# A change to a kernel

A Trainium2 kernel in raw Bass. Each change is traced through the code before it is run; then its result is given, and at the end why.

## The inputs

From the reference program:

~~~python
D_MODEL = 1024
BATCH = 1
SEQ = 1024
DEPTH = 1
N_META = 16
EPS = 1e-6
ATT_HEADS = 8
Q_LORA = 384
KV_LORA = 256
QK_NOPE = 128
QK_ROPE = 64
V_HEAD = 128
ROPE_THETA = 10000.0
ATT_WIDTH = ATT_HEADS * V_HEAD
Q_BLOCK = 128
SSM_HEADS = 16
SSM_HEAD_DIM = 64
SSM_WIDTH = SSM_HEADS * SSM_HEAD_DIM
SSM_GROUPS = 2
SSM_HEADS_PER_GROUP = SSM_HEADS // SSM_GROUPS
SSM_STATE = 128
CONV_K = 4
CHUNK = 128
CONV_DIM = SSM_WIDTH + 2 * SSM_GROUPS * SSM_STATE
MIX_WIDTH = ATT_WIDTH + SSM_WIDTH
D_FF = 4 * D_MODEL
IN_SPLITS = (Q_LORA, KV_LORA, QK_ROPE, SSM_WIDTH, CONV_DIM, SSM_HEADS)
IN_WIDTH = sum(IN_SPLITS)
IN_OFFSETS = tuple(int(v) for v in np.cumsum(IN_SPLITS)[:-1])
kernel_name = "hymba_mla_ssd_sandwich_layer"
_drawn_inputs = setup_inputs
def setup_inputs(seed: int = 0) -> dict:
    key = jax.random.key(seed)
    ks = jax.random.split(key, 24)
    f32 = jnp.float32
    def nrm(k, shape, fan_in):
        return jax.random.normal(k, shape, f32) * (fan_in ** -0.5)
    def gain(k, shape):
        return 1.0 + 0.05 * jax.random.normal(k, shape, f32)
    dt0 = jnp.exp(jax.random.uniform(ks[10], (DEPTH, SSM_HEADS), f32) * (jnp.log(0.1) - jnp.log(0.001)) + jnp.log(0.001))
    return {
        "x": jax.random.normal(ks[0], (BATCH, SEQ, D_MODEL), f32),
        "meta_tokens": jax.random.normal(ks[1], (N_META, D_MODEL), f32),
        "norm_mix_pre": gain(ks[2], (DEPTH, D_MODEL)),
        "w_in": nrm(ks[3], (DEPTH, D_MODEL, IN_WIDTH), D_MODEL),
        "q_a_norm": gain(ks[4], (DEPTH, Q_LORA)),
        "w_q_up": nrm(ks[5], (DEPTH, Q_LORA, ATT_HEADS * (QK_NOPE + QK_ROPE)), Q_LORA),
        "kv_a_norm": gain(ks[6], (DEPTH, KV_LORA)),
        "w_kv_up": nrm(ks[7], (DEPTH, KV_LORA, ATT_HEADS * (QK_NOPE + V_HEAD)), KV_LORA),
        "conv_w": nrm(ks[8], (DEPTH, CONV_K, CONV_DIM), CONV_K),
        "conv_b": 0.01 * jax.random.normal(ks[9], (DEPTH, CONV_DIM), f32),
        "dt_bias": dt0 + jnp.log(-jnp.expm1(-dt0)),
        "a_log": jnp.log(jax.random.uniform(ks[11], (DEPTH, SSM_HEADS), f32, 1.0, 16.0)),
        "d_skip": gain(ks[12], (DEPTH, SSM_HEADS)),
        "ssm_norm": gain(ks[13], (DEPTH, SSM_WIDTH)),
        "w_out": nrm(ks[14], (DEPTH, MIX_WIDTH, D_MODEL), MIX_WIDTH),
        "norm_mix_post": gain(ks[15], (DEPTH, D_MODEL)),
        "norm_mlp_pre": gain(ks[16], (DEPTH, D_MODEL)),
        "w_mlp_up": nrm(ks[17], (DEPTH, D_MODEL, D_FF), D_MODEL),
        "w_mlp_down": nrm(ks[18], (DEPTH, D_FF, D_MODEL), D_FF),
        "norm_mlp_post": gain(ks[19], (DEPTH, D_MODEL)),
    }
def setup_inputs(seed=0):
    import zlib
    import numpy as np
    out = dict(_drawn_inputs(seed))
    spreads = {}
    factors = {'q_a_norm': 8.0, 'kv_a_norm': 8.0, 'conv_b': 39.329, 'd_skip': 8.0, 'ssm_norm': 8.0}
    for name, (base, spread) in spreads.items():
        noise = np.random.default_rng([zlib.crc32(name.encode()), seed]).standard_normal(out[name].shape)
        drawn = base * np.exp(spread * noise) if base else spread * noise
        out[name] = __import__('jax').numpy.asarray(drawn.astype(out[name].dtype))
    for name, factor in factors.items():
        out[name] = (out[name] * factor).astype(out[name].dtype)
    return out
~~~

## The kernel

This version passes the check below. Parts that the changes do not touch are left out, as marked.

~~~python
import numpy as np
import concourse.bass as bass
from concourse import mybir
F32 = mybir.dt.float32
F32R = mybir.dt.float32r
BF16 = mybir.dt.bfloat16
ALU = mybir.AluOpType
ACT = mybir.ActivationFunctionType
AX = mybir.AxisListType
P = 128
D = 1024
SEQ = 1024
META = 16
POS = SEQ + META
KD = D // P
NT = SEQ // P
QL, KVL, ROPE, NOPE, VH = 384, 256, 64, 128, 128
HEADS = 8
# ... lines 19 to 25 left out
TC = [(0, 348), (348, 346), (694, 346)]
RING = 16
STAGES = 4
# ... lines 29 to 36 left out
    def renew(self, keep):
        self.nc.clear_and_free_semaphores([s for n, s in self.of.items() if n not in keep])
        self.of = {n: s for n, s in self.of.items() if n in keep}
        self.nc.all_engine_barrier()
# ... lines 41 to 43 left out
    def at(self, name, shape, dt, offset):
        size = (int(np.prod(shape[1:])) * mybir.dt.size(dt) + 31) // 32 * 32
        assert self.base + offset + size <= self.nc.sbuf_usable_end, (name, offset, size)
        return self.nc.alloc_sbuf_tensor_at(name, list(shape), dt, offset=self.base + offset), offset + size
# ... lines 48 to 54 left out
O_STAGE = O_RING + RING * 512 * 8
O_R = O_STAGE + STAGES * 512 * 4
O_DT = 212256
O_TABLES = O_DT - 3520
class K:
    pass
def setup(nc, io):
    k = K()
    k.nc, k.io, k.sem, m = nc, io, Sems(nc), Map(nc)
# ... lines 64 to 71 left out
    k.zero, o = m.at("zero", [P, 8], F32, o)
# ... lines 73 to 83 left out
    k.ps = nc.alloc_psum_tensor("ps", [P, 8, 512], F32)
    dr = lambda n, s, dt: nc.dram_tensor(n, s, dt, kind="Internal").ap()
# ... lines 86 to 88 left out
    pair = lambda n, s: [dr(n + "hi", s, F32), dr(n + "lo", s, F32)]
# ... lines 90 to 93 left out
    k.d_qr = pair("d_qr", (HEADS * ROPE, SEQ))
# ... lines 95 to 102 left out
def load_block(sp, k, fam, n, src):
# ... lines 104 to 106 left out
    sp.dma_start(k.stage[:, n % STAGES, 0:width], src).then_inc(k.sem(f"{fam}_landed{n % STAGES}"), 16)
def cut_block(pool, k, fam, n, width, turn=0, by_stages=0):
    pool.wait_ge(k.sem(f"{fam}_landed{n % STAGES}"), 16 * (n // STAGES + 1) + by_stages)
    src = k.stage[:, n % STAGES, 0:width]
    hi, lo = k.whi[:, n % RING, 0:width], k.wlo[:, n % RING, 0:width]
    pool.tensor_tensor(hi, src, k.zero[:, 0:1].broadcast_to([P, width]), ALU.add).then_inc(k.sem(fam + "_hi"), 1)
    pool.wait_ge(k.sem(fam + "_hi"), n + 1 + turn)
    pool.tensor_tensor(lo, src, hi.bitcast(F32), ALU.subtract).then_inc(k.sem(fam + "_cut"), 1)
def cut_hi(act, k, fam, n):
    act.wait_ge(k.sem(f"{fam}_landed{n % STAGES}"), 16 * (n // STAGES + 1))
    act.activation(k.whi[:, n % RING, :], k.stage[:, n % STAGES, :], ACT.Copy).then_inc(k.sem(fam + "_hi"), 1)
def cut_lo(dve, k, fam, n):
    dve.wait_ge(k.sem(fam + "_hi"), n + 1)
    dve.tensor_tensor(k.wlo[:, n % RING, :], k.stage[:, n % STAGES, :], k.whi[:, n % RING, :].bitcast(F32), ALU.subtract).then_inc(k.sem(fam + "_cut"), 1)
def head_weights(sp, k, h):
# ... lines 122 to 130 stand in the diff
        a, hi, lo = (x[:, :, :].rearrange("p a b -> p (a b)") for x in (src, *dst))
# ... lines 132 to 137 stand in the diff
    o = O_R
    for s in ("hi", "lo"):
        t, o = m.at("hT" + s, [P, KD, POS], F32R, o)
        k.hT.append(t)
# ... lines 142 to 147 left out
    win = io["w_in"][0]
    wqu = io["w_q_up"][0]
    cols = [(OFF_X, 512), (OFF_X + 512, 512), (OFF_X + 1024, 512), (0, QL), (OFF_KV, KVL + ROPE), (OFF_Z, 512), (OFF_Z + 512, 512)]
# ... lines 151 to 153 left out
    with nc.Block() as block:
        @block.sync
        def _(sp):
            sp.dma_start(k.ident[:, :], io["c_ident"]).then_inc(sem("c_in"), 16)
            sp.dma_start(cst[:, 0, :], io["c_tri"]).then_inc(sem("c_in"), 16)
# ... lines 159 to 175 left out
        def _(act):
            def square(t):
                rows = P if t < NT else META
# ... lines 179 to 202 left out
            act.wait_ge(sem("mt"), 1)
# ... lines 204 to 231 left out
            dve.tensor_tensor(mtmp[:, :, :], ps[:, 0, 0:P].rearrange("p (a b) -> p a b", a=KD), w, ALU.mult).then_inc(sem("mt"), 1)
            dve.wait_ge(sem("t_hi"), 2 * KD + 1)
            dve.wait_ge(sem("mt"), 1)
# ... lines 235 to 268 left out
def phase_project(k):
    nc, sem, m, ps, io, hT = k.nc, k.sem, k.map, k.ps, k.io, k.hT
# ... lines 271 to 281 left out
    o_top = o
# ... lines 283 to 291 left out
    kro, oc = m.at("kro", [P, NT + 1, P], F32, oc)
# ... lines 293 to 301 left out
    assert oc <= o_top
    k.da = []
    od = O_TABLES
    for s in ("hi", "lo"):
        t, od = m.at("da" + s, T9, F32R, od)
        k.da.append(t)
    k.acum, od = m.at("acum", T9, F32, od)
    k.ecum, od = m.at("ecum", T9, F32, od)
    k.dend, od = m.at("dend", T9, F32, od)
# ... lines 311 to 316 stand in the diff
    dtb, av = k.spare[:, P:P + SH], k.spare[:, P + SH:P + 2 * SH]
# ... lines 318 to 343 stand in the diff
        t, oh = m.at("qrT" + s, [P, 2, 4, P], F32R, oh)
        k.qrT.append(t)
    assert oh <= k.o_work
# ... lines 347 to 349 left out
    PASSES = ((0, 0), (0, 1), (1, 0))
    NW = NT + NT + 1
    KQ, KK = QL // P, KVL // P
# ... lines 353 to 365 left out
            eng.wait_ge(sem("kro_done"), 2)
# ... lines 367 to 380 left out
    with nc.Block() as block:
        @block.sync
        def _(sp):
# ... lines 384 to 399 left out
            for f in range(NX):
# ... lines 401 to 424 left out
                loads({4: 24, 5: 28, 8: 30, 9: 33, 10: 36}.get(f, 0))
# ... lines 426 to 430 left out
                if g == NT:
                    loads(nb + KQ)
# ... lines 433 to 438 stand in the diff
                    sp.dma_start(k.d_qr[i][:, P * t:P * t + P].rearrange("(a p) n -> p a n", p=P),
                                 k.qrT[i][:, t % 2, :, :].bitcast(F32)).then_inc(sem(f"qr_sent{t % 2}"), 16)
# ... lines 441 to 446 left out
        def _(pool):
            for n in range(AHEAD, nb + KQ):
                if n % 8 == 0 and n >= RING:
# ... lines 450 to 455 stand in the diff
        def _(pe):
            def turn_x(f, parts):
                pe.wait_ge(sem("xc_done"), f + 1)
                for part in parts:
                    bank = (6, 7, 6)[part]
# ... lines 461 to 467 left out
                    else:
                        for i in range(4):
                            c0 = META + P * (4 * part + i)
# ... lines 471 to 502 left out
            for t in range(NT + 1):
# ... lines 504 to 507 left out
                c0 = META + P * t if t < NT else 0
# ... lines 509 to 545 left out
            for n in range(13):
                bank = 4 + n % 4
                if n >= 4:
                    pe.wait_ge(sem("lat_lo"), n - 3)
                if n < 6:
                    pe.wait_ge(sem("cq_scaled"), NT)
# ... lines 552 to 558 stand in the diff
                        t = 4 * half + i
                        if n < 6:
                            src = cqs[:, t, P * (n // 2):P * (n // 2) + P]
                        elif n < 10:
                            kk = (n - 6) // 2
                            src = cks[:, t, P * kk:P * kk + P]
                        else:
                            src = kro[:, t, :]
                        mm = pe.transpose(ps[:, bank, P * i:P * i + P], src, k.ident[:, :])
                else:
                    for i in range(3):
                        src = cks[0:META, NT, P * i:P * i + P] if i < 2 else kro[0:META, NT, :]
                        mm = pe.transpose(ps[:, bank, META * i:META * i + META], src, k.ident[0:META, 0:META])
                mm.then_inc(sem("lat_turned"), 1)
            def turn_qr(t):
                for half in range(2):
                    pe.wait_ge(sem(f"qro_done{half}"), t + 1)
                if t < 2:
                    pe.wait_ge(sem("lat_lo"), 13)
# ... lines 578 to 582 left out
            pe.wait_ge(sem("lat_lo"), 13)
# ... lines 584 to 599 left out
        def _(act):
            def out_x(f, part):
                act.wait_ge(sem("x_turned"), 3 * f + part + 1)
                src = ps[:, 6, :].rearrange("p (a b) -> p a b", b=P) if part == 0 else ps[0:META, 6, 0:P]
                if f < KD:
                    if part == 0 and f >= 2:
                        act.wait_ge(sem(f"xt_sent{f % 2}"), 32 * (f // 2))
                    dst = xt[:, f % 2, 0:4, :] if part == 0 else xt[0:META, f % 2, NT, :]
# ... lines 608 to 639 left out
            for t in range(NW):
                if t < NT:
                    act.wait_ge(sem("cq_out"), t + 1)
                    rows, src = P, cqs[:, t, :]
                else:
                    act.wait_ge(sem("ck_out"), t - NT + 1)
                    rows = P if t < NW - 1 else META
                    src = cks[0:rows, t - NT, 0:KVL]
# ... lines 648 to 653 left out
            for g in range(2 * NT):
# ... lines 655 to 661 left out
                if g == 10:
                    act.wait_ge(sem("p_dt"), 1)
                    act.activation(flat9(k.da[0]), flat9(pb), ACT.Copy).then_inc(sem("p_da"), 1)
# ... lines 665 to 673 left out
            for n in range(13):
                act.wait_ge(sem("lat_turned"), n + 1)
                c0 = 512 * (n % 2)
                src = ps[:, 4 + n % 4, :]
                if n < 6:
                    act.activation(k.cqT[0][:, n // 2, c0:c0 + 512], src, ACT.Copy, scale=col(k, "qa", n // 2)).then_inc(sem("lat_hi"), 1)
                elif n < 10:
# ... lines 681 to 691 stand in the diff
                    act.wait_ge(sem(f"z_sent{t}"), 64)
                else:
                    for half in range(2):
                        act.wait_ge(sem(f"qro_done{half}"), t - 3)
                act.activation(zs[:, t % 4, :], ps[:, t % 4, :], ACT.Copy).then_inc(sem("qr_raw"), 1)
            for t in range(2):
                raw_qr(t)
            for t in range(NT):
# ... lines 700 to 704 left out
                act.activation(k.qrT[0][:, t % 2, :, :], ps[:, 4 + t % 2, :].rearrange("p (a b) -> p a b", b=P), ACT.Copy).then_inc(sem("qrT_hi"), 1)
        @block.vector
        def _(dve):
            dve.memset(pre[:, :, 0:4], 0.0).then_inc(sem("pad_set"), 1)
            dve.memset(ss[:, :], 1.0).then_inc(sem("stat_set"), 1)
            def out_x(f, parts):
# ... lines 711 to 715 left out
                for part in parts:
# ... lines 717 to 722 left out
                    if part < 2:
                        src = ps[:, 6 + part, :].rearrange("p (a b) -> p a b", b=P)
                        hi, lo = (x[:, 4 * part:4 * part + 4, :] for x in bt)
                    else:
                        src = ps[0:META, 6, 0:P]
                        hi, lo = (x[0:META, NT, :] for x in bt)
                    dve.tensor_tensor(lo, src, hi.bitcast(F32), ALU.subtract).then_inc(sem(name), 1)
            for f in range(NX):
# ... lines 731 to 740 left out
                for i in range(4):
                    w = col(k, "convw", 4 * f + i)
                    src = pre[:, f % 2, 1 + i:1 + i + POS]
# ... lines 744 to 749 left out
                if f >= KD:
# ... lines 751 to 753 left out
                    dve.tensor_tensor(fb[1][:, :], xc[:, f % 2, META:POS], fb[0][:, :].bitcast(F32), ALU.subtract).then_inc(sem("bc_lo"), 1)
            dve.wait_ge(sem("wdt_in"), 16)
            dve.wait_ge(sem("x_done"), NX)
            wd = [w[:, 0:KD, KVL + ROPE:KVL + ROPE + SH] for w in W]
            dve.tensor_copy(wd[0], wdt).then_inc(sem("wdt_cut"), 1)
            dve.wait_ge(sem("wdt_cut"), 1)
            dve.tensor_tensor(wd[1], wdt, wd[0].bitcast(F32), ALU.subtract).then_inc(sem("wdt_cut"), 1)
# ... lines 761 to 763 left out
                dve.wait_ge(sem(name), 32 * GROUPS)
            dve.wait_ge(sem("bc_sent"), 32 * 2 * GROUPS)
# ... lines 766 to 777 stand in the diff
                dve.tensor_copy(cks[0:rows, t, :], ps[0:rows, t % 4, 0:KVL + ROPE]).then_inc(sem("ck_raw"), 1)
                dve.tensor_copy(k.dt[0:rows, t, :], ps[0:rows, t % 4, KVL + ROPE:KVL + ROPE + SH]).then_inc(sem("ck_out"), 1)
            def tables(dve):
# ... lines 781 to 786 left out
                dve.tensor_tensor(raw, raw, dtb.unsqueeze(1).broadcast_to(T9), ALU.add).then_inc(sem("p_x"), 1)
# ... lines 788 to 790 left out
                dve.tensor_scalar(flat9(pa), flat9(pb), 1.0, None, ALU.add).then_inc(sem("p_w"), 1)
                dve.wait_ge(sem("p_ln"), 1)
                dve.tensor_scalar(flat9(pa), flat9(pa), -1.0, None, ALU.add).then_inc(d, 1)
# ... lines 794 to 796 left out
                dve.tensor_tensor(flat9(pa), flat9(pa), flat9(acum), ALU.add).then_inc(d, 1)
# ... lines 798 to 810 left out
                dve.tensor_tensor(flat9(da[1]), flat9(pb), flat9(da[0]).bitcast(F32), ALU.subtract).then_inc(sem("p_da"), 1)
# ... lines 812 to 815 left out
                dve.tensor_tensor(flat9(pa), flat9(pc), flat9(acum), ALU.subtract).then_inc(sem("p_diff"), 1)
            dve.wait_ge(sem("lat_sq"), NW)
            rsqrt_before(dve, k, v[:, 0:NT], ss[:, 0:NT], 1.0 / QL, "lat_v", 1)
            rsqrt_before(dve, k, v[:, NT:NW], ss[:, NT:NW], 1.0 / KVL, "lat_v", 2)
# ... lines 820 to 822 left out
            for t in range(NT + 1):
                rows = P if t < NT else META
                dve.tensor_scalar(cks[0:rows, t, 0:KVL], cks[0:rows, t, 0:KVL], r[0:rows, NT + t:NT + t + 1], None,
                                  ALU.mult).then_inc(sem("ck_scaled"), 1)
            dve.wait_ge(sem("rope_in"), 16)
            dve.wait_ge(sem("ck_out"), NT + 1)
            x1, x2 = cks[:, :, KVL:KVL + 32], cks[:, :, KVL + 32:KVL + 64]
# ... lines 830 to 835 stand in the diff
                src = ps[:, 4 + n % 4, :]
                if n == 12:
                    dve.wait_ge(sem("lat_turned"), 13)
                    w = k.par[:, PARAM["kva"]:PARAM["kva"] + 2].unsqueeze(2).broadcast_to([P, 2, META])
                    dve.tensor_tensor(mt[:, 0:2, :], ps[:, 4, 0:2 * META].rearrange("p (a b) -> p a b", a=2), w, ALU.mult).then_inc(sem("lat_mt"), 1)
                    dve.tensor_copy(mt[:, 2, :], ps[:, 4, 2 * META:3 * META]).then_inc(sem("lat_mt"), 1)
# ... lines 842 to 848 stand in the diff
                    hi, lo = (x[:, n // 2, c0:c0 + 512] for x in k.cqT)
                    w = col(k, "qa", n // 2)
                elif n < 10:
                    kk = (n - 6) // 2
# ... lines 853 to 860 stand in the diff
                if t >= 2:
                    dve.wait_ge(sem(f"qr_sent{t % 2}"), 32 * (t // 2))
                dve.tensor_tensor(k.qrT[1][:, t % 2, :, :], ps[:, 4 + t % 2, :].rearrange("p (a b) -> p a b", b=P), k.qrT[0][:, t % 2, :, :].bitcast(F32),
                                  ALU.subtract).then_inc(sem("qrT_lo"), 1)
# ... lines 865 to 869 left out
def rotate(dve, k, x1, x2, cos, sin, a, b, out1, out2, name, turn):
# ... lines 871 to 877 left out
    dve.tensor_tensor(out1, a, b, ALU.subtract).then_inc(k.sem(name + "_done"), 1)
# ... lines 879 to 882 left out
    dve.tensor_tensor(out2, a, b, ALU.add).then_inc(k.sem(name + "_done"), 1)
def wo_blocks(k):
    wo = k.io["w_out"][0]
    return [wo[D * part + P * kk:D * part + P * kk + P, 512 * c:512 * c + 512] for part in range(2) for c in range(2) for kk in range(KD)]
def phase_attend(k):
    nc, sem, m, ps, io = k.nc, k.sem, k.map, k.ps, k.io
    o = O_RING
    def pair(name, shape, o):
# ... lines 891 to 911 stand in the diff
    KQ, KK = QL // P, KVL // P
    PASSES = ((0, 0), (0, 1), (1, 0))
    width = lambda b: META + P * (b + 1)
    start = lambda b: 0 if b % 2 == 0 else 4 * 512 - width(b)
    TURN, OUT, PROJ = 4, 6, 7
    batches = [(b, p0, min(4, b + 2 - p0)) for b in range(NT) for p0 in range(0, b + 2, 4)]
    NB = len(batches)
    assert NB % 2 == 0
# ... lines 920 to 953 stand in the diff
                if left >= 1:
                    sp.wait_ge(sem("a_s"), NT * h + 1)
                    rotated(h + 1, 1 - u)
                for g in range(2):
                    outputs(h, g)
            for q in range(2):
                sp.wait_ge(sem(f"qr_sent{q}"), 32 * NT // 2)
# ... lines 961 to 976 stand in the diff
        @block.tensor
        def _(pe):
            def piece(h, u, n, first=False):
                if n in (0, 2):
                    pe.wait_ge(sem("a_cut"), 4 * h + 2 + n)
# ... lines 982 to 1012 stand in the diff
                if b >= 2 or not first:
                    pe.wait_ge(sem("a_exp"), NT * h + b - 1)
                cuts = sorted({s0, s0 + n} | {c for c in range(0, 2048, 512) if s0 < c < s0 + n})
                tiles = [(c - s0, d - s0) for c, d in zip(cuts[:-1], cuts[1:])][::-1]
                d0, d1 = n - P, n
                for i, (c0, c1) in enumerate(tiles):
                    if b == NT - 1 and i == len(tiles) - 1:
                        pe.wait_ge(sem("a_exp"), NT * h + b)
                    out = flat[:, s0 + c0:s0 + c1]
                    q = slice(P * b, P * b + P)
                    pe.matmul(out, qT[u][0][:, q], kT[u][0][:, c0:c1], start=True, stop=False)
                    lo, hi = max(c0, d0), min(c1, d1)
                    if lo < hi:
# ... lines 1026 to 1033 stand in the diff
                for i, (_, p0, np_) in of_block(b):
                    if i >= 2:
                        pe.wait_ge(sem("a_t_lo"), NB * h + i - 1)
                    for j in range(np_):
# ... lines 1038 to 1089 stand in the diff
                for i, (_, p0, np_) in of_block(b):
                    act.wait_ge(sem("a_t"), NB * h + i + 1)
                    act.activation(pT[0][:, p0:p0 + np_, P * (b % 4):P * (b % 4) + P],
                                   ps[:, TURN + i % 2, 0:P * np_].rearrange("p (a b) -> p a b", b=P), ACT.Copy).then_inc(sem("a_t_hi"), 1)
# ... lines 1094 to 1098 left out
            def out(h, g):
                act.wait_ge(sem("a_o"), 2 * h + g + 1)
                act.wait_ge(sem(f"a_sent{g}"), 32 * h + 1)
                act.activation(oT[0][:, g, :], ps[:, OUT, :], ACT.Copy).then_inc(sem("a_o_hi"), 1)
            def piece(h, u, n, bank=PROJ):
# ... lines 1104 to 1125 stand in the diff
                exp(0, b)
# ... lines 1127 to 1137 stand in the diff
        @block.vector
        def _(dve):
            dve.memset(bias[:, 0:1], 0.0).then_inc(sem("a_o_lo"), 1)
# ... lines 1141 to 1154 left out
            def low(h, b):
                for i, (_, p0, np_) in of_block(b):
                    dve.wait_ge(sem("a_t_hi"), NB * h + i + 1)
                    hi, lo = (x[:, p0:p0 + np_, P * (b % 4):P * (b % 4) + P] for x in pT)
                    dve.tensor_tensor(lo, ps[:, TURN + i % 2, 0:P * np_].rearrange("p (a b) -> p a b", b=P), hi.bitcast(F32),
                                      ALU.subtract).then_inc(sem("a_t_lo"), 1)
            def out(h, g):
                dve.wait_ge(sem("a_o_hi"), 2 * h + g + 1)
# ... lines 1163 to 1178 stand in the diff
                for b in range(3):
                    most(h + 1, b)
                    if b == 0:
                        normalise(h, NT - 1)
# ... lines 1183 to 1192 stand in the diff
                most(0, b)
                if b:
                    normalise(0, b - 1)
# ... lines 1196 to 1206 stand in the diff
            out(HEADS - 1, 1)
def phase_ssd(k):
    nc, sem, m, ps, io = k.nc, k.sem, k.map, k.ps, k.io
    o = O_R
    def pair(name, shape, o):
        a, o = m.at(name + "hi", shape, F32R, o)
        b, o = m.at(name + "lo", shape, F32R, o)
        return (a, b), o
    xs, o = m.at("s_x", [P, SSMW], F32, o)
    zs, o = m.at("s_z", [P, SSMW], F32, o)
    bT, o = pair("s_bT", [P, GROUPS, P], o)
    cT, o = pair("s_cT", [P, GROUPS, P], o)
# ... lines 1219 to 1244 left out
    PASSES = ((0, 0), (0, 1), (1, 0))
# ... lines 1246 to 1250 left out
    with nc.Block() as block:
        @block.sync
        def _(sp):
            rows = lambda a, t: a.rearrange("(t p) n -> t p n", p=P)[t]
# ... lines 1255 to 1681 left out
def phase_out(k):
    nc, sem, m, ps, io = k.nc, k.sem, k.map, k.ps, k.io
# ... lines 1684 to 1709 left out
    e_h, oh = m.at("e_h", [P, NT, D], F32, O_R)
    e_wrow, oh = m.at("e_wrow", [P, D], F32, oh)
    e_junk, oh = m.at("e_junk", [P, D], F32, oh)
    ss, v, s_, r, t1, bias = k.st
    W = (k.whi, k.wlo)
    PASSES = ((0, 0), (0, 1), (1, 0))
# ... lines 1716 to 1718 left out
    rows = lambda a, t: a.rearrange("(t p) n -> t p n", p=P)[t]
# ... lines 1720 to 1728 left out
    with nc.Block() as block:
# ... lines 1730 to 1941 left out
        def _(dve):
# ... lines 1943 to 1979 left out
            def add(g, n):
# ... lines 1981 to 2016 left out
            for t in range(NT):
                add(g, 2 * t)
                add(g, 2 * t + 1)
# ... lines 2020 to 2022 left out
                dve.scalar_tensor_tensor(acc[:, t, :], acc[:, t, :], r[:, t:t + 1], e_wrow[:, :], ALU.mult, ALU.mult).then_inc(sem("e_scaled"), 1)
def build(nc, io):
# ... lines 2025 to 2031 stand in the diff
_INS = ["x", "meta_tokens", "w_in", "w_q_up", "w_kv_up", "dt_bias", "a_log", "d_skip", "ssm_norm", "w_out",
        "norm_mix_post", "w_mlp_up", "w_mlp_down", "norm_mlp_post"]
def _constants():
    inv = np.float32(10000.0) ** (-np.arange(0, ROPE, 2, dtype=np.float32) / np.float32(ROPE))
    ang = np.arange(POS, dtype=np.float32)[:, None] * inv.astype(np.float32)[None, :]
    table = np.concatenate([np.cos(ang), np.sin(ang)], axis=1).astype(np.float32)
    rope = np.zeros((P, NT + 1, ROPE), np.float32)
    rope[:, :NT] = table[META:].reshape(NT, P, ROPE).transpose(1, 0, 2)
# ... lines 2040 to 2056 left out
def _declare(nc, arrays):
    io = {n: nc.dram_tensor(n, a.shape, mybir.dt.from_np(a.dtype), kind="ExternalInput").ap() for n, a in arrays.items()}
    io["out"] = nc.dram_tensor("out", (1, SEQ, D), F32, kind="ExternalOutput").ap()
# ... lines 2060 to 2068 left out
~~~

## The check

Each version is built for the chip and then run in the instruction-level simulator with its race detector on. The run must end, and the outputs must be finite and agree with the reference within bounds. A version can fail by a data race, a semaphore race, a deadlock, NaN or inf, wrong values, a read of memory that it has not written, or a refusal by the build. The simulator fills memory that was never written with NaN and refuses most reads of bytes that still belong to an earlier tile. The race detector takes semaphore waits and drains, with what follows from them, as order. Queue order serves between TensorE's matmuls and transposes, except in the row-tile case below; on another engine it does not order a compute instruction's write after an earlier compute instruction's read, whatever the distance. It also counts as data races, when nothing orders them, two engines on one PSUM bank and 32-partition quadrant, reads included; two matmuls from different row tiles of one tiling mode into one bank and quadrant; and two Pool instructions in which different Q7 cores both read or both write the same 16 partitions, the cores being counted from each operand's start partition. A wait on an engine's compute instruction covers its earlier compute instructions. Most reads of SBUF or PSUM bytes last written under another tensor's name are refused, padding included.

## Change 1, to the kernel above

~~~diff
--- before.py
+++ after.py
@@ -122,9 +122,13 @@
     wqh = k.io["w_q_up"][0].rearrange("(k p) (h c) -> h p k c", p=P, h=HEADS)
     wkh = k.io["w_kv_up"][0].rearrange("(k p) (h c) -> h p k c", p=P, h=HEADS)
     sp.dma_start(k.wq_f[:, :, :], wqh[h][:, :, 0:NOPE]).then_inc(k.sem("a_q_in"), 16)
-    sp.dma_start(k.wkv_f[:, :, :], wkh[h]).then_inc(k.sem("a_kv_in"), 16)
+    sp.dma_start(k.wk_f[:, :, :], wkh[h][:, :, 0:NOPE]).then_inc(k.sem("a_k_in"), 16)
+def pair_weights(sp, k, i):
+    for u in range(2):
+        src = k.io["w_kv_up"][0].rearrange("(k p) (g u c) -> u g p k c", p=P, g=HEADS // 2, u=2)[u]
+        sp.dma_start(k.wv_f[:, :, u, :], src[i][:, :, NOPE:NOPE + VH]).then_inc(k.sem("a_v_in"), 16)
 def cut_head(pool, k, h, used=None):
-    for n, (src, dst, name) in enumerate(((k.wq_f, k.wq, "a_q_in"), (k.wkv_f, k.wkv, "a_kv_in"))):
+    for n, (src, dst, name) in enumerate(((k.wq_f, k.wq, "a_q_in"), (k.wk_f, k.wk, "a_k_in"))):
         pool.wait_ge(k.sem(name), 16 * h + 16)
         if used:
             used(n)
@@ -132,6 +136,12 @@
         pool.tensor_tensor(hi, a, k.zero[:, 0:1].broadcast_to([P, a.shape[-1]]), ALU.add).then_inc(k.sem("a_cut"), 1)
         pool.wait_ge(k.sem("a_cut"), 4 * h + 2 * n + 1)
         pool.tensor_tensor(lo, a, hi.bitcast(F32), ALU.subtract).then_inc(k.sem("a_cut"), 1)
+def cut_pair(pool, k, i):
+    pool.wait_ge(k.sem("a_v_in"), 32 * i + 32)
+    a, hi, lo = (x[:, :, :, :].rearrange("p a u b -> p (a u b)") for x in (k.wv_f, *k.wv))
+    pool.tensor_tensor(hi, a, k.zero[:, 0:1].broadcast_to([P, a.shape[-1]]), ALU.add).then_inc(k.sem("a_v_cut"), 1)
+    pool.wait_ge(k.sem("a_v_cut"), 2 * i + 1)
+    pool.tensor_tensor(lo, a, hi.bitcast(F32), ALU.subtract).then_inc(k.sem("a_v_cut"), 1)
 def phase_norm(k):
     nc, sem, m, ps, io = k.nc, k.sem, k.map, k.ps, k.io
     k.hT = []
@@ -311,6 +321,7 @@
     k.cdec, od = m.at("cdec", T9, F32, od)
     k.dsk, od = m.at("dskip", [P, SH], F32, od)
     assert od <= O_DT
+    o_rope = o
     rope, o = m.at("rope", [P, NT + 1, ROPE], F32, o)
     assert o <= O_TABLES
     wdt = k.spare[:, 0:P].rearrange("p (k n) -> p k n", n=SH)
@@ -318,26 +329,31 @@
     o = O_DT
     k.dt, o = m.at("dt", [P, NT + 1, SH], F32, o)
     oh = O_R
-    k.cqT, k.ckT, k.krT, k.qrT = [], [], [], []
-    for lst, name, shape in ((k.cqT, "cqT", [P, QL // P, SEQ]), (k.ckT, "ckT", [P, KVL // P, POS]), (k.krT, "krT", [P, POS])):
+    k.cqT, k.ckT, k.qrT = [], [], []
+    for lst, name, shape in ((k.cqT, "cqT", [P, QL // P, SEQ]), (k.ckT, "ckT", [P, KVL // P, POS])):
         for s in ("hi", "lo"):
             t, oh = m.at(name + s, shape, F32R, oh)
             lst.append(t)
+    k.krT, oh = m.at("krT", [P, POS], F32R, oh)
     k.o_lat = oh
-    k.wq, k.wkv = [], []
+    k.wq, k.wk, k.wv = [], [], []
     ow = O_RING + 59648
     for s in ("hi", "lo"):
         t, ow = m.at("wq" + s, [P, QL // P, NOPE], F32R, ow)
         k.wq.append(t)
     k.wq_f, ow = m.at("wq_f", [P, QL // P, NOPE], F32, ow)
     assert ow <= O_STAGE
-    ow = O_R + 120192
+    ow = o_top
     k.o_wkv = ow
     for s in ("hi", "lo"):
-        t, ow = m.at("wkv" + s, [P, KVL // P, NOPE + VH], F32R, ow)
-        k.wkv.append(t)
-    k.wkv_f, ow = m.at("wkv_f", [P, KVL // P, NOPE + VH], F32, ow)
-    assert ow <= O_TABLES
+        t, ow = m.at("wk" + s, [P, KVL // P, NOPE], F32R, ow)
+        k.wk.append(t)
+    k.wk_f, ow = m.at("wk_f", [P, KVL // P, NOPE], F32, ow)
+    for s in ("hi", "lo"):
+        t, ow = m.at("wv" + s, [P, KVL // P, 2, VH], F32R, ow)
+        k.wv.append(t)
+    k.wv_f, ow = m.at("wv_f", [P, KVL // P, 2, VH], F32, ow)
+    assert ow <= o_rope
     mt, oh = m.at("mtmp2", [P, 3, META], F32, oh)
     qro, oh = m.at("qro", [P, 2, HEADS, ROPE], F32, oh)
     for s in ("hi", "lo"):
@@ -433,6 +449,7 @@
             for name in ("bt_sent", "btm_sent"):
                 sp.wait_ge(sem(name), 32 * GROUPS)
             head_weights(sp, k, 0)
+            pair_weights(sp, k, 0)
             for t in range(NT):
                 sp.wait_ge(sem("qrT_lo"), t + 1)
                 for i in range(2):
@@ -450,6 +467,7 @@
                     chunk_used(pool, n // 8 - 2)
                 cut_block(pool, k, "w", n, k.blocks[n].shape[-1] if n < nb else 512)
             cut_head(pool, k, 0)
+            cut_pair(pool, k, 0)
             for t in range(NT):
                 rotate_half(pool, t, 1, tc, td)
         @block.tensor
@@ -552,7 +570,7 @@
                 elif n < 10:
                     pe.wait_ge(sem("ck_scaled"), NT + 1)
                 else:
-                    pe.wait_ge(sem("kro_done"), 2)
+                    pe.wait_ge(sem("kro_done"), 3)
                 half = n % 2
                 if n < 12:
                     for i in range(4):
@@ -681,11 +699,11 @@
                     kk = (n - 6) // 2
                     act.activation(k.ckT[0][:, kk, META + c0:META + c0 + 512], src, ACT.Copy, scale=col(k, "kva", kk)).then_inc(sem("lat_hi"), 1)
                 elif n < 12:
-                    act.activation(k.krT[0][:, META + c0:META + c0 + 512], src, ACT.Copy).then_inc(sem("lat_hi"), 1)
+                    act.activation(k.krT[:, META + c0:META + c0 + 512], src, ACT.Copy).then_inc(sem("lat_hi"), 1)
                 else:
                     act.wait_ge(sem("lat_mt"), 2)
                     act.activation(k.ckT[0][:, :, 0:META], mt[:, 0:2, :], ACT.Copy).then_inc(sem("lat_hi"), 1)
-                    act.activation(k.krT[0][:, 0:META], mt[:, 2, :], ACT.Copy).then_inc(sem("lat_hi"), 1)
+                    act.activation(k.krT[:, 0:META], mt[:, 2, :], ACT.Copy).then_inc(sem("lat_hi"), 1)
             def raw_qr(t):
                 act.wait_ge(sem("qr_done"), t + 1)
                 if t < 4:
@@ -766,12 +784,11 @@
             for q in range(2):
                 dve.wait_ge(sem(f"xt_sent{q}"), 32 * KD // 2)
             dve.memset(cks[:, NT, :], 0.0).then_inc(sem("rest_set"), 1)
-            dve.memset(kro[:, :, ROPE:P], 0.0).then_inc(sem("rest_set"), 1)
             dve.memset(k.dt[:, NT, :], 0.0).then_inc(sem("rest_set"), 1)
             for t in range(NT):
                 dve.wait_ge(sem("cq_done"), t + 1)
                 dve.tensor_copy(cqs[:, t, :], ps[:, t % 4, 0:QL]).then_inc(sem("cq_out"), 1)
-            dve.wait_ge(sem("rest_set"), 3)
+            dve.wait_ge(sem("rest_set"), 2)
             for t in range(NT + 1):
                 rows = P if t < NT else META
                 dve.wait_ge(sem("ck_done"), t + 1)
@@ -830,6 +847,8 @@
             cos, sin = rope[:, :, 0:32], rope[:, :, 32:64]
             a3, b3 = ta[:, 0:288].rearrange("p (t c) -> p t c", c=32), tb[:, 0:288].rearrange("p (t c) -> p t c", c=32)
             rotate(dve, k, x1, x2, cos, sin, a3, b3, kro[:, :, 0:32], kro[:, :, 32:64], "kro", 0)
+            dve.wait_ge(sem("kro_done"), 2)
+            dve.tensor_copy(kro[:, :, ROPE:P], kro[:, :, 0:ROPE]).then_inc(sem("kro_done"), 1)
             tables(dve)
             for n in range(13):
                 c0 = 512 * (n % 2)
@@ -842,7 +861,8 @@
                     dve.wait_ge(sem("lat_hi"), 14)
                     dve.wait_ge(sem("lat_mt"), 2)
                     dve.tensor_tensor(k.ckT[1][:, :, 0:META], mt[:, 0:2, :], k.ckT[0][:, :, 0:META].bitcast(F32), ALU.subtract).then_inc(sem("lat_m"), 1)
-                    dve.tensor_tensor(k.krT[1][:, 0:META], mt[:, 2, :], k.krT[0][:, 0:META].bitcast(F32), ALU.subtract).then_inc(sem("lat_lo"), 1)
+                    low = k.krT[ROPE:P, 0:META]
+                    dve.tensor_tensor(low, mt[ROPE:P, 2, :], low.bitcast(F32), ALU.subtract).then_inc(sem("lat_lo"), 1)
                     continue
                 dve.wait_ge(sem("lat_hi"), n + 1)
                 if n < 6:
@@ -853,8 +873,8 @@
                     hi, lo = (x[:, kk, META + c0:META + c0 + 512] for x in k.ckT)
                     w = col(k, "kva", kk)
                 else:
-                    hi, lo = (x[:, META + c0:META + c0 + 512] for x in k.krT)
-                    w = 1.0
+                    hi = lo = k.krT[ROPE:P, META + c0:META + c0 + 512]
+                    src, w = ps[ROPE:P, 4 + n % 4, :], 1.0
                 dve.scalar_tensor_tensor(lo, src, w, hi.bitcast(F32), ALU.mult, ALU.subtract).then_inc(sem("lat_lo"), 1)
             def low_qr(t):
                 dve.wait_ge(sem("qrT_hi"), t + 1)
@@ -891,21 +911,22 @@
         a, o = m.at(name + "hi", shape, F32R, o)
         b, o = m.at(name + "lo", shape, F32R, o)
         return (a, b), o
-    kT, v, qT, qr = {}, {}, {}, {}
+    kT, qT, qr = {}, {}, {}
     for u in range(2):
         kT[u], o = pair(f"kT{u}", [P, POS], o)
-        v[u], o = pair(f"v{u}", [P, NT + 1, VH], o)
         qT[u], o = pair(f"qT{u}", [P, SEQ], o)
         if u == 0:
-            qr[u], o = pair(f"qr{u}", [ROPE, SEQ], o)
+            qr[0], o = pair("qr0", [P, SEQ], o)
+            both, o = m.at("v", [P, 2, 2, NT + 1, VH], F32R, o)
+            v = [both[:, :, x, :, :] for x in range(2)]
     assert o <= O_RING + 59648
     o = k.o_lat
     pT, o = pair("pT", [P, NT + 1, 512], o)
     oT, o = pair("oT", [P, 2, 512], o)
     prob, o = m.at("prob", [P, 4, POS], F32, o)
-    qr[1], o = pair("qr1", [ROPE, SEQ], o)
+    qr[1], o = pair("qr1", [P, SEQ], o)
     assert o <= k.o_wkv
-    wq, wkv = k.wq, k.wkv
+    wq, wk, wv = k.wq, k.wk, k.wv
     k.wo_blocks = wo_blocks(k)
     mx, nb, sm, rs, bias = k.st[0], k.st[1], k.st[2], k.st[3], k.st[4]
     flat = ps[:, :, :].rearrange("p a b -> p (a b)")
@@ -920,34 +941,38 @@
     first_batch = [next(i for i, x in enumerate(batches) if x[0] == b) for b in range(NT)]
     def of_block(b):
         return [(i, x) for i, x in enumerate(batches) if x[0] == b]
-    FIRST_BANKS = (7, 6, 5, 4, 2, 1, 7)
+    FIRST_BANKS = (7, 6, 5, 4, 2)
     def evacs(n, u, bank=PROJ):
         pbank = ps[:, bank, :]
         if n < 2:
             return [(pbank, [x[:, 512 * n:512 * n + 512] for x in qT[u]])]
-        if n < 5:
-            c0, w = TC[n - 2]
-            e = [(ps[:, bank, 0:w], [x[:, c0:c0 + w] for x in kT[u]])]
-            if n == 4:
-                e.append((ps[0:META, bank, w:w + VH], [x[0:META, NT, :] for x in v[u]]))
-            return e
-        q = n - 5
-        return [(pbank.rearrange("p (a b) -> p a b", b=VH), [x[:, 4 * q:4 * q + 4, :] for x in v[u]])]
-    PIECES = 7
-    NE = 8
-    before = [n + (n > 4) for n in range(PIECES + 1)]
+        c0, w = TC[n - 2]
+        return [(ps[:, bank, 0:w], [x[:, c0:c0 + w] for x in kT[u]])]
+    def evac_v(n):
+        if n == VPIECES - 1:
+            return ps[0:META, OUT, 0:2 * VH].rearrange("p (u c) -> p u c", u=2), [x[0:META, :, NT, :] for x in v]
+        return ps[:, OUT, :].rearrange("p (t u c) -> p t u c", t=2, u=2), [x[:, :, 2 * n:2 * n + 2, :].rearrange("p u t c -> p t u c") for x in v]
+    PIECES = 5
+    NE = PIECES
+    VPIECES = 5
+    V_AT = {3: (0, 1), 4: (2, 3), 5: (4,)}
     with nc.Block() as block:
         @block.sync
         def _(sp):
             def rotated(h, u):
                 for i in range(2):
-                    sp.dma_start(qr[u][i][:, :].bitcast(F32), k.d_qr[i].rearrange("(h c) t -> h c t", c=ROPE)[h]).then_inc(sem("a_qr_in"), 16)
+                    for c in range(2):
+                        sp.dma_start(qr[u][i][ROPE * c:ROPE * c + ROPE, :].bitcast(F32),
+                                     k.d_qr[i].rearrange("(h c) t -> h c t", c=ROPE)[h]).then_inc(sem("a_qr_in"), 16)
             def outputs(h, g):
                 sp.wait_ge(sem("a_o_lo"), 2 * h + g + 2)
                 for i in range(2):
                     sp.dma_start(k.d_att[i].rearrange("(h c) t -> h c t", c=VH)[h][:, 512 * g:512 * g + 512],
                                  oT[i][:, g, :].bitcast(F32)).then_inc(sem(f"a_sent{g}"), 16)
-            def head(h, u, left):
+            def head(h, u, left, pairs=None):
+                if pairs is not None:
+                    sp.wait_ge(sem("a_v_cut"), 2 * pairs + 2)
+                    pair_weights(sp, k, pairs + 1)
                 if left >= 2:
                     sp.wait_ge(sem("a_cut"), 4 * h + 8)
                     head_weights(sp, k, h + 2)
@@ -961,16 +986,24 @@
             rotated(0, 0)
             head_weights(sp, k, 1)
             with sp.Fori(0, HEADS // 2 - 1) as i:
-                for u in range(2):
-                    head(2 * i + u, u, 2)
+                head(2 * i, 0, 2, i)
+                head(2 * i + 1, 1, 2)
             head(HEADS - 2, 0, 1)
             for n in range(RING // 2):
                 load_block(sp, k, "u", n, k.wo_blocks[n])
             head(HEADS - 1, 1, 0)
         @block.gpsimd
         def _(pool):
-            with pool.Fori(1, HEADS) as h:
+            def next_head(h):
                 cut_head(pool, k, h, lambda n: pool.wait_ge(sem("a_proj"), PIECES * (h - 1) + (PIECES if n else 2)))
+            for x in v:
+                pool.memset(x[:, :, NT, :].bitcast(F32), 0.0).then_inc(sem("a_v_set"), 1)
+            with pool.Fori(0, HEADS // 2 - 1) as i:
+                next_head(2 * i + 1)
+                pool.wait_ge(sem("a_vproj"), VPIECES * i + VPIECES)
+                cut_pair(pool, k, i + 1)
+                next_head(2 * i + 2)
+            next_head(HEADS - 1)
             pool.wait_ge(sem("a_o"), 2 * HEADS - 2)
             for n in range(RING // 2):
                 cut_block(pool, k, "u", n, 512)
@@ -982,31 +1015,35 @@
                 bank = FIRST_BANKS[n] if first else PROJ
                 pbank = ps[:, bank, :]
                 if not first:
-                    pe.wait_ge(sem("a_e_lo"), NE * h + before[n])
-                elif n == PIECES - 1:
-                    pe.wait_ge(sem("a_e_lo"), before[1])
+                    pe.wait_ge(sem("a_e_lo"), NE * h + n)
                 if n < 2:
                     for kk in range(KQ):
                         for a, b in PASSES:
                             mm = pe.matmul(pbank, wq[a][:, kk, :], k.cqT[b][:, kk, 512 * n:512 * n + 512],
                                            start=(kk == 0 and (a, b) == (0, 0)), stop=(kk == KQ - 1 and a == 1))
-                elif n < 5:
+                else:
                     c0, w = TC[n - 2]
                     for kk in range(KK):
                         for a, b in PASSES:
-                            mm = pe.matmul(ps[:, bank, 0:w], wkv[a][:, kk, 0:NOPE], k.ckT[b][:, kk, c0:c0 + w],
+                            mm = pe.matmul(ps[:, bank, 0:w], wk[a][:, kk, :], k.ckT[b][:, kk, c0:c0 + w],
                                            start=(kk == 0 and (a, b) == (0, 0)), stop=(kk == KK - 1 and a == 1))
-                tiles = [(TC[2][1], 0)] if n == 4 else [(VH * j, META + P * (4 * (n - 5) + j)) for j in range(4)] if n > 4 else []
-                for at, c0 in tiles:
+                mm.then_inc(sem("a_proj"), 1)
+            def values(i, n):
+                if n == 0:
+                    pe.wait_ge(sem("a_v_cut"), 2 * i + 2)
+                    pe.wait_ge(sem("a_o_lo"), 4 * i + 1)
+                else:
+                    pe.wait_ge(sem("a_v_lo"), VPIECES * i + n)
+                for j, c0 in [(0, 0)] if n == VPIECES - 1 else [(j, META + P * (2 * n + j)) for j in range(2)]:
                     for kk in range(KK):
                         for a, b in PASSES:
-                            mm = pe.matmul(ps[:, bank, at:at + VH], k.ckT[a][:, kk, c0:c0 + P], wkv[b][:, kk, NOPE:NOPE + VH],
+                            mm = pe.matmul(ps[:, OUT, 2 * VH * j:2 * VH * j + 2 * VH], k.ckT[a][:, kk, c0:c0 + P], wv[b][:, kk, :, :].rearrange("p u c -> p (u c)"),
                                            start=(kk == 0 and (a, b) == (0, 0)), stop=(kk == KK - 1 and a == 1))
-                mm.then_inc(sem("a_proj"), 1)
+                mm.then_inc(sem("a_vproj"), 1)
             def scores(h, u, b, first=False):
                 n, s0 = width(b), start(b)
                 if b == 0:
-                    pe.wait_ge(sem("a_qr_in"), 32 * h + 32)
+                    pe.wait_ge(sem("a_qr_in"), 64 * h + 64)
                 need = {0: 3, 2: 4, 5: 5}.get(b)
                 if need:
                     pe.wait_ge(sem("a_e_lo"), NE * h + need)
@@ -1026,8 +1063,8 @@
                         pe.matmul(flat[:, s0 + lo:s0 + hi], k.mask_b[:, :], k.ident_b[:, lo - d0:hi - d0], start=False, stop=False)
                     pe.matmul(out, qT[u][0][:, q], kT[u][1][:, c0:c1], start=False, stop=False)
                     pe.matmul(out, qT[u][1][:, q], kT[u][0][:, c0:c1], start=False, stop=False)
-                    for a, c in PASSES:
-                        mm = pe.matmul(out, qr[u][a][:, q], k.krT[c][0:ROPE, c0:c1], start=False, stop=(a == 1))
+                    for a in range(2):
+                        mm = pe.matmul(out, qr[u][a][:, q], k.krT[:, c0:c1], start=False, stop=(a == 1))
                 mm.then_inc(sem("a_s"), 1)
             def turn(h, b):
                 pe.wait_ge(sem("a_p"), NT * h + b + 1)
@@ -1038,52 +1075,53 @@
                         c0 = 0 if p0 + j == 0 else META + P * (p0 + j - 1)
                         mm = pe.transpose(ps[:, TURN + i % 2, P * j:P * j + P], prob[:, b % 4, c0:c0 + P], k.ident[:, :])
                     mm.then_inc(sem("a_t"), 1)
-            def weigh(h, u, g):
+            def weigh(h, i, u, g):
                 pe.wait_ge(sem("a_t_lo"), NB * h + (first_batch[4] if g == 0 else NB))
                 pe.wait_ge(sem("a_o_lo"), 2 * h + g + 1)
-                if g == 0:
-                    pe.wait_ge(sem("a_e_lo"), NE * h + NE)
+                if g == 0 and u == 0:
+                    pe.wait_ge(sem("a_v_lo"), VPIECES * i + VPIECES)
                 last = 4 * g + 3
                 for j in range(-1, last + 1):
-                    rows = slice(0, META if j < 0 else P)
                     vt = NT if j < 0 else j
                     c0 = P * max(0, j - 4 * g)
                     for a, b in PASSES:
-                        mm = pe.matmul(ps[:, OUT, c0:512], v[u][a][rows, vt, :], pT[b][rows, j + 1, c0:512],
+                        mm = pe.matmul(ps[:, OUT, c0:512], v[a][:, u, vt, :], pT[b][:, j + 1, c0:512],
                                        start=(j < 0 and (a, b) == (0, 0)), stop=(j == last and a == 1))
                 mm.then_inc(sem("a_o"), 1)
-            def late(h, u, more):
+            def late(h, i, u, more):
                 for b in range(3, NT):
                     scores(h, u, b)
+                    for n in V_AT.get(b, ())[:1] if u == 0 else ():
+                        values(i, n)
                     if more:
                         piece(h + 1, 1 - u, b - 3)
                     if b == 6:
-                        weigh(h, u, 0)
+                        weigh(h, i, u, 0)
                     turn(h, b - 2)
-            def next_early(h, u):
+                    for n in V_AT.get(b, ())[1:] if u == 0 else ():
+                        values(i, n)
+            def next_early(h, i, u):
                 for b in range(3):
                     scores(h + 1, 1 - u, b)
                     if b < 2:
-                        piece(h + 1, 1 - u, 5 + b)
                         turn(h, NT - 2 + b)
-                weigh(h, u, 1)
+                weigh(h, i, u, 1)
                 turn(h + 1, 0)
             for n in range(PIECES):
                 piece(0, 0, n, True)
             for b in range(3):
                 scores(0, 0, b, True)
             turn(0, 0)
-            pe.wait_ge(sem("a_e_lo"), NE)
             with pe.Fori(0, HEADS // 2 - 1) as i:
                 for u in range(2):
-                    late(2 * i + u, u, True)
-                    next_early(2 * i + u, u)
-            late(HEADS - 2, 0, True)
-            next_early(HEADS - 2, 0)
-            late(HEADS - 1, 1, False)
+                    late(2 * i + u, i, u, True)
+                    next_early(2 * i + u, i, u)
+            late(HEADS - 2, HEADS // 2 - 1, 0, True)
+            next_early(HEADS - 2, HEADS // 2 - 1, 0)
+            late(HEADS - 1, HEADS // 2 - 1, 1, False)
             for b in (NT - 2, NT - 1):
                 turn(HEADS - 1, b)
-            weigh(HEADS - 1, 1, 1)
+            weigh(HEADS - 1, HEADS // 2 - 1, 1, 1)
         @block.scalar
         def _(act):
             def high(h, b):
@@ -1104,22 +1142,30 @@
                 act.wait_ge(sem("a_proj"), PIECES * h + n + 1)
                 for src, dst in evacs(n, u, bank):
                     act.activation(dst[0], src, ACT.Copy).then_inc(sem("a_e_hi"), 1)
-            def late(h, u, more):
+            def values(i, n):
+                act.wait_ge(sem("a_vproj"), VPIECES * i + n + 1)
+                src, dst = evac_v(n)
+                act.activation(dst[0], src, ACT.Copy).then_inc(sem("a_v_hi"), 1)
+            def late(h, i, u, more):
                 for b in range(3, NT):
+                    for n in V_AT.get(b, ())[:1] if u == 0 else ():
+                        values(i, n)
                     if more:
                         piece(h + 1, 1 - u, b - 3)
                     high(h, b - 2)
                     exp(h, b)
+                    for n in V_AT.get(b, ())[1:] if u == 0 else ():
+                        values(i, n)
                     if b == 6:
                         out(h, 0)
             def next_early(h, u):
                 for b in range(3):
                     if b < 2:
-                        piece(h + 1, 1 - u, 5 + b)
                         high(h, NT - 2 + b)
                     exp(h + 1, b)
                 out(h, 1)
                 high(h + 1, 0)
+            act.wait_ge(sem("a_v_set"), 2)
             for n in range(PIECES):
                 piece(0, 0, n, FIRST_BANKS[n])
             for b in range(3):
@@ -1127,11 +1173,11 @@
             high(0, 0)
             with act.Fori(0, HEADS // 2 - 1) as i:
                 for u in range(2):
-                    late(2 * i + u, u, True)
+                    late(2 * i + u, i, u, True)
                     next_early(2 * i + u, u)
-            late(HEADS - 2, 0, True)
+            late(HEADS - 2, HEADS // 2 - 1, 0, True)
             next_early(HEADS - 2, 0)
-            late(HEADS - 1, 1, False)
+            late(HEADS - 1, HEADS // 2 - 1, 1, False)
             for b in (NT - 2, NT - 1):
                 high(HEADS - 1, b)
             out(HEADS - 1, 1)
@@ -1163,16 +1209,24 @@
                 dve.tensor_tensor(oT[1][:, g, :], ps[:, OUT, :], oT[0][:, g, :].bitcast(F32), ALU.subtract).then_inc(sem("a_o_lo"), 1)
             def piece(h, u, n, bank=PROJ):
                 e = evacs(n, u, bank)
-                dve.wait_ge(sem("a_e_hi"), NE * h + before[n] + len(e))
+                dve.wait_ge(sem("a_e_hi"), NE * h + n + 1)
                 for src, dst in e:
                     dve.tensor_tensor(dst[1], src, dst[0].bitcast(F32), ALU.subtract).then_inc(sem("a_e_lo"), 1)
-            def late(h, u, more):
+            def values(i, n):
+                dve.wait_ge(sem("a_v_hi"), VPIECES * i + n + 1)
+                src, dst = evac_v(n)
+                dve.tensor_tensor(dst[1], src, dst[0].bitcast(F32), ALU.subtract).then_inc(sem("a_v_lo"), 1)
+            def late(h, i, u, more):
                 for b in range(3, NT):
                     most(h, b)
                     normalise(h, b - 1)
+                    for n in V_AT.get(b, ())[:1] if u == 0 else ():
+                        values(i, n)
                     if more:
                         piece(h + 1, 1 - u, b - 3)
                     low(h, b - 2)
+                    for n in V_AT.get(b, ())[1:] if u == 0 else ():
+                        values(i, n)
                     if b == 6:
                         out(h, 0)
             def next_early(h, u):
@@ -1183,10 +1237,10 @@
                     else:
                         normalise(h + 1, b - 1)
                     if b < 2:
-                        piece(h + 1, 1 - u, 5 + b)
                         low(h, NT - 2 + b)
                 out(h, 1)
                 low(h + 1, 0)
+            dve.wait_ge(sem("a_v_set"), 2)
             for n in range(PIECES):
                 piece(0, 0, n, FIRST_BANKS[n])
             for b in range(3):
@@ -1196,11 +1250,11 @@
             low(0, 0)
             with dve.Fori(0, HEADS // 2 - 1) as i:
                 for u in range(2):
-                    late(2 * i + u, u, True)
+                    late(2 * i + u, i, u, True)
                     next_early(2 * i + u, u)
-            late(HEADS - 2, 0, True)
+            late(HEADS - 2, HEADS // 2 - 1, 0, True)
             next_early(HEADS - 2, 0)
-            late(HEADS - 1, 1, False)
+            late(HEADS - 1, HEADS // 2 - 1, 1, False)
             normalise(HEADS - 1, NT - 1)
             for b in (NT - 2, NT - 1):
                 low(HEADS - 1, b)
@@ -2025,7 +2079,7 @@
     k = setup(nc, io)
     phase_norm(k)
     phase_project(k)
-    k.sem.renew(("a_q_in", "a_kv_in", "a_cut", "qr_sent0", "qr_sent1"))
+    k.sem.renew(("a_q_in", "a_k_in", "a_v_in", "a_v_cut", "a_cut", "qr_sent0", "qr_sent1"))
     phase_attend(k)
     phase_ssd(k)
     phase_out(k)
~~~

### Trace

1. The diff, in order.
   - `head_weights` loads only the key half into `wk_f`; `pair_weights` and `cut_pair` handle values for two heads (`a_v_in`, `a_v_cut`).
   - Project: `wk`/`wv` sit at `o_top`; `krT` becomes one tile; `kro` columns 64:128 become a copy; `rest_set` drops to 2 and `kro_done` rises to 3.
   - Attend: one `v` tile, `qr` on 128 partitions, `PIECES` 5, new `values` through bank OUT (6), K=128 rope products, full-row `weigh`, `a_v_set` memsets.
   - `renew` keeps the new names.

2. Bytes in the ring area. kT is 2·4160 = 8320 per head slot, qT 8192, qr0 8192, `v` 2·2·9·128·4 = 18432. The sum 16640 + 16384 + 8192 + 18432 is 59648, exactly the asserted limit. The order is kT0, qT0, qr0 (ends 24704), `v` to 43136, kT1, qT1. `v` is u-major, so its u=0 half ends at 33920.

3. Do the `u` ring cuts, made after `a_o >= 14`, hit head 7's data? Slots 0..7 of both parts hold 32768 bytes. The declarations are left out. With hi and lo adjacent per slot, they end at 32768, below 33920, where v[1] begins; the old layout put kT1 at the same 33920. Had hi and lo been separate halves, the old kT1 would have been hit as well, at 32768 to 49152. The boundary is unchanged.

4. Space at `o_top`: `wk` takes 3·1024 and `wv` 3·2048, 9216 in all, bounded by `assert ow <= o_rope`. The tiles formerly there are in left-out lines. A `bt` pair of [P, 9, 128] would be 9216 bytes, and SP waits `bt_sent` and `btm_sent` before both loads. Pool's cuts follow the loads through `a_k_in` and `a_v_in`. Live `cks`, `cqs` and `kro` seem to belong to the `oc` chain, which is asserted to end by `o_top`. Nothing printed shows a clash.
   In attend, `o_lat` is O_R + 45376 and the work ends at O_R + 115264; the assert against `o_wkv` has an unseen operand.

5. The key rope. DVE rotates (`kro_done` 2), waits 2, copies columns 0:64 to 64:128 (3), and PE waits 3 from n=10 on. Rows 16+ of tile NT come from zeroed `cks`, so the copy reads written bytes. Other waits at 2 are still met by the first two increments alone. Who else waited `rest_set` at 3 is not shown; the only printed wait became 2, matching two memsets.

6. `krT` packing. ACT writes all 128 rows rounded; DVE, after `lat_hi` n+1, subtracts in place on rows 64:128. For n=12 it waits 14: twelve pieces plus two. Its two SBUF inputs both start at partition 64, the same quadrant, so the Trainium skill's warning under "VectorE: DVE Perf Modes" does not apply. Rows 0:64 hold hi, rows 64:128 hold lo. With `qr` doubled, a=0 gives qhi·(khi+klo) and a=1 gives qlo·(khi+klo). All terms are present, and `stop` falls on a=1.

7. `qr` loads. Four DMAs per head give 64, against `64 * h + 64`. Head h+1's are issued after `a_s >= 8h+1`, which follows the PE wait for 64h+64 and head h-1's last score. So increments of two heads cannot mix, and slot 1-u is free.

8. First pieces. Banks are 7, 6, 5, 4, 2. Scores b=0, 1, 2 use banks 0, 3, 0. Scores b=3 has width 528 and start 1520, so it touches bank 2, and `wait a_e_lo NE` was removed. Is piece 4 still being read? `scores` waits `a_exp >= 2`. ACT issued piece 4's copy before those exps, and each exp follows DVE's maximum, issued after piece 4's subtraction. A wait covers earlier instructions, so both reads are ordered. `turn(0, 0)` in bank 4 waits `a_p`, equally later. Bank 6's first `values` comes after that turn on PE.

9. Score needs: `a_e_lo` 3 covers q0, q1 and key columns below 348. b=2 has width 400 and waits 4; b=4 has 656, under 694; b=5 has 784 and waits 5. Five pieces fit b=3..7. `a_proj` thresholds 5(h-1)+2 and 5(h-1)+5 match.

10. Bank 6 over a pair, i=0: `values(0,0)` waits `a_v_cut` 2 and `a_o_lo` 1; values 1..4 wait `a_v_lo` 1..4; `weigh(0, g=0)` waits 5. For i=1, `a_o_lo` is 1 + 4 outs = 5 = 4i+1. For i=3, 13. ACT waits `a_vproj` and DVE waits `a_v_hi`, so the bank never has two engines at once. The two 256-column groups run one after the other, so the second `start` clearing the bank's bits is harmless by the Trainium skill's PSUM page. The `v` overwrite in head 2i follows head 2i-1's `weigh` in PE order.

11. Could the interleaving deadlock? b=3: PE runs scores, values 0, piece 0, turn 1, values 1. ACT runs values 0, piece 0, high 1, exp 3, values 1. DVE runs most 3, normalise 2, values 0, piece 0, low 1, values 1. Each item depends only on items earlier in the other lists. b=4 takes 2 and 3, b=5 takes 4.
    Pool: head 1, then `a_vproj` 5, pair 1, head 2; the last trip ends with pair 3 and head 6, then head 7. SP issues pair i+1 after `a_v_cut` 2i+2, already reached by the previous trip's cut. Pair 1's load therefore precedes Pool's need of `a_v_in` 64. No cycle appears.

12. Meta tile. `weigh` now reads all 128 rows of `v[.., NT]`. Pool zeroes the tile for both parts under the same name; ACT and DVE wait `a_v_set` 2 before any evacuation, and those write rows 0:16 only. pT slot 0 rows 16+ are transposed probabilities, finite, multiplied by zero. The smallest `prob` width is 144, above 128, so all rows are written.

13. Operand shapes. `evac_v` destination is p, t (step 128), u (step 2304), c: three free dims, which fits the three 3-D patterns the Trainium skill gives for a tensor_tensor instruction, with partitions kept apart. The source is 512 contiguous columns. The weight view "(g u c)" with c=256 gives head 2g+u, and the slice NOPE:NOPE+VH takes its values. The rhs is N=256, legal.

14. The riskiest new access is the full-row read of `v` at NT, closed by `a_v_set` and `a_v_lo`; next is scores b=3 over bank 2, closed through `a_exp`. Remaining doubt lies in the unseen tiles at `o_top` and the asserts. The forecast is a pass.

Verdict before the run: it passes the check (chance of passing: 82 in 100).

### Result

The version passed the check. It also gave the right result on a Trainium2 chip.

## Why change 1 passed

A near version failed with a data race:

~~~text
RaceCondition: Single-core race (core 0)
WRITE(ring_64) without proper synchronization with prior op READ(kT1hi_3876) which is PE instruction #3691, but this WRITE is only synchronized with PE instructions through #3651.
Prior Instruction I-5336 :  PE Matmult out=[dt.float32@ps_set+1264:[[4096, 128], [1, 272]]] in=[dt.float32r@kT1hi_3876_set:[[1040, 128], [1, 272]], dt.float32r@qT1lo_3879_set+640:[[1024, 128], [1, 128]]] start_tensor_calc=False stop_tensor_calc=False tile_size=(128, 128) tile_position=(0, 0) 
[cut]
~~~

From that version to this one:

~~~diff
--- before.py
+++ after.py
@@ -916,6 +916,8 @@
         kT[u], o = pair(f"kT{u}", [P, POS], o)
         qT[u], o = pair(f"qT{u}", [P, SEQ], o)
-    v, o = pair("v", [P, 2, NT + 1, VH], o)
-    qr[0], o = pair("qr0", [P, SEQ], o)
+        if u == 0:
+            qr[0], o = pair("qr0", [P, SEQ], o)
+            both, o = m.at("v", [P, 2, 2, NT + 1, VH], F32R, o)
+            v = [both[:, :, x, :, :] for x in range(2)]
     assert o <= O_RING + 59648
     o = k.o_lat
~~~

The easiest place to break is the end of attention. Pool waits only for `sem("a_o"), 2 * HEADS - 2` (14, head 6's last `weigh`), then cuts eight `w_out` blocks into the ring while PE still works on head 7, which is u=1. Those blocks hold 8 · 512 · 8 = 32768 bytes. The tensors there must therefore be ones that head 7 no longer reads.

In this version they are: kT0 and qT0 (16512 bytes), qr0 to 24704, then `both`. Its axes are u, then hi/lo, so the u=0 half ends at 33920. Everything below 32768 is u=0 data, and the u=1 half, kT1 and qT1 lie above. `if u == 0:` together with the shape `[P, 2, 2, NT + 1, VH]` keeps that.

The near version placed `v` and `qr[0]` after the loop, so kT1hi ran from 16512 to 20672. Its message names exactly this: WRITE `ring_64` against PE's READ of `kT1hi_3876`, with the write ordered only through PE #3651 and the read at #3691. The 272 columns at `ps_set+1264` match scores b=5 of a u=1 head, likely head 7. The rule comes from the check: queue order does not cross engines, so Pool needs a wait that covers PE's read. The Trainium skill likewise orders engines only through semaphores.

The trace in hindsight. Step 3 decided it: it asked whether the ring cuts reach head 7's data and compared 32768 with 33920. It rested on left-out declarations of the ring. The near version's race on kT1hi at 16512 to 20672 agrees with its adjacent hi/lo reading, since separate halves would have covered 0 to 16384 and 32768 to 49152.

Step 3 is false in one phrase: "33920, where v[1] begins". `v[1]` is the lo part, `both[:, :, 1]`, and begins at 24704 + 4608 = 29312. What begins at 33920 is the u=1 half. The boundary of 33920 is right.

Step 4 guessed at the former tiles at `o_top`, and step 5 left other `rest_set` waits open. The passing run settles both for the checker, along with the unseen asserts.

To carry over. When attention tensors are re-laid in memory that the next phase's ring fills early, add up the bytes the early blocks cover. Check that every tensor below that mark has its last read covered by the ring writer's wait, here `a_o` at 14.
